# A change to a kernel

A Trainium2 kernel in raw Bass. Each change is traced through the code before it is run; then its result is given, and at the end why.

## The inputs

From the reference program:

~~~python
D_MODEL = 1024
BATCH = 1
SEQ = 256
DEPTH = 2
CHUNK = 64
D_MIX = D_MODEL
D_LRU = D_MIX // 2
LRU_BLOCKS = 8
LRU_BLOCK = D_LRU // LRU_BLOCKS
CONV_WIDTH = 4
LRU_C = 8.0
D_ATTN = D_MIX - D_LRU
HEAD_DIM = 64
N_Q_HEADS = D_ATTN // HEAD_DIM
N_KV_HEADS = 2
Q_PER_KV = N_Q_HEADS // N_KV_HEADS
D_KV = N_KV_HEADS * HEAD_DIM
WINDOW = 128
WINDOW_CHUNKS = WINDOW // CHUNK
BAND = WINDOW_CHUNKS * CHUNK
ROT_DIM = HEAD_DIM // 4
ROPE_THETA = 500000.0
MASK_VALUE = -1e30
OFF_GATE = D_LRU
OFF_Q = 2 * D_LRU
OFF_K = OFF_Q + D_ATTN
OFF_V = OFF_K + D_KV
D_IN = OFF_V + D_KV
D_FF = 2816
N_EXPERTS = 8
TOP_K = 2
D_FF_EXPERT = 2816
MOE_BLOCK = 256
N_DENSE = (DEPTH + 1) // 2
N_MOE = DEPTH // 2
DEEPNORM_ALPHA = (2 * DEPTH) ** 0.25
DEEPNORM_BETA = (8 * DEPTH) ** -0.25
LN_EPS = 1e-5
kernel_name = 'hybrid_rglru_swa_moe_deepnorm'
F32 = jnp.float32
~~~

The reference program's inputs, by name, type and shape:

~~~text
x: float32 [1, 256, 1024]
ln1_g: float32 [2, 1024]
ln1_b: float32 [2, 1024]
w_in: float32 [2, 1024, 1792]
conv_w: float32 [2, 4, 512]
conv_b: float32 [2, 512]
lru_wa: float32 [2, 8, 64, 64]
lru_ba: float32 [2, 512]
lru_wx: float32 [2, 8, 64, 64]
lru_bx: float32 [2, 512]
lru_lambda: float32 [2, 512]
attn_sink: float32 [2, 8]
w_out: float32 [2, 1024, 1024]
ln2_g: float32 [2, 1024]
ln2_b: float32 [2, 1024]
ffn_w_gate: float32 [1, 1024, 2816]
ffn_w_up: float32 [1, 1024, 2816]
ffn_w_down: float32 [1, 2816, 1024]
router_w: float32 [1, 1024, 8]
router_b: float32 [1, 8]
exp_w_gate: float32 [1, 8, 1024, 2816]
exp_w_up: float32 [1, 8, 1024, 2816]
exp_w_down: float32 [1, 8, 2816, 1024]
~~~

## The kernel

This version passes the check below. Parts that the changes do not touch are left out, as marked.

~~~python
from contextlib import ExitStack
import numpy as np
import concourse.bass as bass
from concourse import mybir
F32 = mybir.dt.float32
F32R = mybir.dt.float32r
I32 = mybir.dt.int32
U32 = mybir.dt.uint32
ALU = mybir.AluOpType
ACT = mybir.ActivationFunctionType
AX = mybir.AxisListType.X
P = 128
T = 256
NT = T // P
D = 1024
KT = D // P
DEPTH = 2
# ... lines 18 to 28 left out
NE = 8
ALPHA = float((2 * DEPTH) ** 0.25)
# ... lines 31 to 36 left out
MIXP = 11
FFP = 3 * NCH
# ... lines 39 to 54 left out
GATHER_AFTER = {17: 0, 20: 1}
# ... lines 56 to 63 left out
FIRST_GATHER_AFTER = {25: 0, 28: 1}
NTAB = NJ + EXTRA + 1
# ... lines 66 to 68 left out
WARM = {"start": 8, "mixer": 2, "dense": 12, "last_mixer": 3, "tile": 4, "tile2": 7, "split": 3, "rank": 7,
# ... lines 70 to 73 left out
class Steps:
    def __init__(self, eng, sem):
        self.eng, self.sem, self.base, self.k = eng, sem, 0, 0
    def link(self, ins):
        self.mark(ins)
        self.settle()
    def mark(self, ins):
        self.k += 1
        ins.then_inc(self.sem, 1)
    def settle(self):
        self.eng.wait_ge(self.sem, self.base + self.k)
def build(nc, W, x_d, par_d, wbd_d, gb_d, cst_d, rt_d, out_d):
    with ExitStack() as ctx:
        def sb(name, shape, dt=F32):
            return ctx.enter_context(nc.sbuf_tensor(name, shape, dt))
        def sem(name):
            return ctx.enter_context(nc.semaphore(name))
        raw = sb("raw", [P, RING, PW])
        whi = sb("whi", [P, SPLIT, PW], F32R)
        wlo = sb("wlo", [P, SPLIT, PW], F32R)
        x = sb("x", [P, NT, D])
        with nc.sbuf_tensor("ah", [P, KT * T], F32R) as ah:
            pass
        xgh = sb("xgh", [P, KT, P], F32R)
        xg = sb("xg", [P, KT, NARROW])
        hT = sb("hT", [P, 2, 2 * P])
        al = sb("al", [P, KT * T], F32R)
        hth = sb("hth", [P, NT, FC], F32R)
        htl = sb("htl", [P, NT, FC], F32R)
        ident = sb("ident", [P, P])
        par = sb("par", [P, DEPTH, PARW])
        cs = sb("cs", [P, NT, 2, ROT])
        nsp = sb("nsp", [P, 5, DEPTH, CT])
        sm = sb("sm", [P, 4, 16])
        bnst = sb("bnst", [P, NT, 2, 6])
        mv = sb("mv", [P, NT, 2])
        rstd = sb("rstd", [P, NT])
        eps = sb("eps", [P, 1])
        extra_i = sb("extra_i", [P, 1], I32)
        jobs_i = sb("jobs_i", [P, NTAB], I32)
# ... lines 114 to 120 stand in the diff
        he = sb("he", [P, FC])
        yh = sb("yh", [P, D], F32R)
        yl = sb("yl", [P, D], F32R)
        xT = sb("xT", [P, KT, T])
        tabs = sb("tabs", [P, 688])
        acc = sb("acc", [P, NT, D])
        gbx = sb("gbx", [P, 2, D])
        xTh = ah[:, :].rearrange("p (k t) -> p k t", k=KT)
        xTl = al[:, :].rearrange("p (k t) -> p k t", k=KT)
        xgl = al[:, 0:KT * P].rearrange("p (k s) -> p k s", k=KT)
        def region(first, n, pat=None, **kw):
            r = scr[:, first:first + n]
            return r.rearrange(pat, **kw) if pat else r
        wbd = region(0, 1024, pat="p (g c n) -> p g c n", g=2, c=CT)
        avec = region(0, 1024, pat="p (c t) -> p c t", c=CT)
        up = region(1024, 1040, pat="p (c t) -> p c t", c=CT)
        tmp = region(1024, 1024, pat="p (c t) -> p c t", c=CT)
        uc = region(2064, 1024, pat="p (c t) -> p c t", c=CT)
        ri = region(3088, 2048, pat="p (g c t) -> p g c t", g=2, c=CT)
        pt = region(3088, 2048, pat="p (b r q) -> p b r q", b=4, r=4)
        gel = region(5136, 1024, pat="p (c t) -> p c t", c=CT)
        qkv = region(6160, 1536, pat="p (t n) -> p t n", t=NT)
        kd = region(7696, 512, pat="p (t g n) -> p t g n", t=NT, g=NKV)
        pr = region(6160, 2048, pat="p (b r k) -> p b r k", b=4, r=4)
        gb = region(6160, 2048, pat="p (a n) -> p a n", a=2)
        qT = region(8208, 1024, pat="p (r t) -> p r t", r=4)
        ropa = region(8208, 320, pat="p (t h n) -> p t h n", t=NT, h=10)
        ropb = region(8528, 320, pat="p (t h n) -> p t h n", t=NT, h=10)
# ... lines 149 to 160 stand in the diff
        lg = small(0, 16, "p (t e) -> p t e", t=NT)
        mx8 = small(16, 16, "p (t e) -> p t e", t=NT)
        ix8 = small(32, 16, "p (t e) -> p t e", t=NT)
        ixf = small(48, 16, "p (t e) -> p t e", t=NT)
        oh = small(64, 32, "p (a t e) -> p a t e", a=2, t=NT)
        mk = small(96, 16, "p (t e) -> p t e", t=NT)
        tw = small(112, 8, "p (a t) -> p a t", a=4)
        wt_e = small(120, 16, "p (t e) -> p t e", t=NT)
        ps_e = small(136, 16, "p (t e) -> p t e", t=NT)
        wt = small(152, 2 * (NTAB + 1), "p (t e) -> p t e", t=NT)
        ps_ = small(188, 2 * NTAB, "p (t e) -> p t e", t=NT)
        wc = small(224, 2)
# ... lines 173 to 178 stand in the diff
            return tabs[:, first:first + NTAB * NE].rearrange("p (j e) -> p j e", j=NTAB)
        key, rank, small_e, job, cap = (tab(NE * i) for i in range(5))
        more1, more2, more, at1, at2 = (tab(NE * i) for i in range(5, 10))
        off, part, ej = (tab(80 + 20 * i, NTAB) for i in range(3))
        in0, in1, in2, prod = (grid(140 + NTAB * NE * i) for i in range(4))
        pairs = tab(140 + 3 * NTAB * NE, NE * NE).rearrange("p (e f) -> p e f", e=NE)
# ... lines 185 to 188 left out
        bank = ctx.enter_context(nc.psum_tensor("bank", [P, 8, 512], F32))
# ... lines 190 to 201 left out
        rt_in = sem("rt_in")
        warm_rdy = sem("warm_rdy")
        x_rdy = sem("x_rdy")
        xT_ps = sem("xT_ps")
# ... lines 206 to 224 left out
        s_ps = sem("s_ps")
        s_max = sem("s_max")
        s_exp = sem("s_exp")
        es_rdy = sem("es_rdy")
# ... lines 229 to 235 stand in the diff
        pt_ps = sem("pt_ps")
        pt_sb = sem("pt_sb")
        o_ps = sem("o_ps")
        wc_rdy = sem("wc_rdy")
# ... lines 240 to 243 left out
        var_rdy = sem("var_rdy")
        std_rdy = sem("std_rdy")
# ... lines 246 to 276 left out
        dve_step = sem("dve_step")
# ... lines 278 to 282 left out
        def xbank(t, g):
            return 6 * t + g
        @block.sync
        def _(sp):
# ... lines 287 to 327 left out
            for n in range(2):
                sp.wait_ge(x_rdy, 2 * (2 * DEPTH - 1) * NT + n + 1)
# ... lines 330 to 333 left out
        def _(pool):
# ... lines 335 to 337 left out
            def low(p):
                for h in range(2):
                    pool.wait_ge(hi_rdy, 2 * p + h + 1)
                    nc.gpsimd.tensor_tensor(wlo[:, p % SPLIT, h * HW:(h + 1) * HW], raw[:, p % RING, h * HW:(h + 1) * HW],
                                            whi[:, p % SPLIT, h * HW:(h + 1) * HW].bitcast(F32),
                                            ALU.subtract).then_inc(pool_lo, 1)
            def job_tables():
# ... lines 345 to 347 left out
                G = nc.gpsimd
# ... lines 349 to 401 left out
                for t in range(NT):
                    link(G.tensor_tensor(prod, in0, rows(ps_e[:, t]), ALU.mult))
                    total(part, prod, prod)
                    ins = G.tensor_tensor(ps_[:, t], part, off, ALU.add)
                    if t == NT - 1:
                        ins.then_inc(tab_rdy, 1)
# ... lines 408 to 413 left out
                for t in range(NT):
                    link(G.tensor_tensor(prod, in0, rows(wt_e[:, t]), ALU.mult))
                    total(part, prod, prod)
                    ins = G.tensor_copy(wt[:, t, 1:NTAB + 1], part)
                    if t == NT - 1:
                        ins.then_inc(tab_rdy, 1)
                    else:
                        link(ins)
            for l in range(DEPTH):
                if l:
                    pool.wait_ge(x_rdy, 4 * l * NT)
                pool.dma_start(scr[:, 0:1024], wbd_d[l]).then_inc(wbd_in, 16)
                if l == DEPTH - 1:
                    pool.wait_ge(ylru_rdy, 2 * DEPTH)
                    pool.dma_start(rtab[:], rt_d).then_inc(rt_in, 16)
                pool.wait_ge(pt_ps, 4 * (l + 1))
                pool.dma_start(gb.rearrange("p a n -> p (a n)"), gb_d[2 * l]).then_inc(gb_in, 16)
                if l == 0:
                    low(POOL_PIECES[0])
                pool.wait_ge(x_rdy, 2 * NT * (2 * l + 1))
                if l == 0:
                    pool.dma_start(gb.rearrange("p a n -> p (a n)"), gb_d[1]).then_inc(gb_in, 16)
# ... lines 436 to 446 left out
        def _(pe):
# ... lines 448 to 452 left out
            def transpose_x(ph, t):
                for g in range(2):
                    if ph == 0:
                        pe.wait_ge(x_in[t], 16)
                        pe.wait_ge(ident_in, 16)
                    else:
                        pe.wait_ge(x_rdy, 2 * (NT * (ph - 1) + t) + g + 1)
                    for k in range(4):
                        last = nc.tensor.transpose(bank[:, xbank(t, g), k * P:(k + 1) * P],
                                                   x[:, t, (4 * g + k) * P:(4 * g + k + 1) * P], ident[:])
                    last.then_inc(xT_ps, 1)
            def keep_warm(n, b, src=ah[:, 4 * T:4 * T + 512]):
                for _ in range(n):
                    nc.tensor.matmul(bank[:, b, :], src[:, 0:P], src, start=True, stop=True)
            def split_ready(ph, t, g):
                pe.wait_ge(xTl_rdy, 4 * ph + 2 * t + g + 1)
# ... lines 469 to 472 left out
            def mixer(l):
                p0 = l * (MIXP + FFP)
# ... lines 475 to 566 left out
                for j in range(2):
                    pe.wait_ge(yl_rdy, 4 * l + j + 1)
                    for t in range(NT):
                        down(p0 + 7 + j, heads(j), j == 0, False, t)
                for b in range(4):
                    pe.wait_ge(p_rdy, 4 * l + b + 1)
                    for r in range(4):
                        last = nc.tensor.transpose(bank[:, SB[b], r * P:(r + 1) * P], pr[:, b, r, :], ident[:])
                    last.then_inc(pt_ps, 1)
                for g in range(NKV):
                    for t in range(NT):
                        for s in range(2):
                            if g == 0:
                                pe.wait_ge(pt_sb, 4 * l + 2 * t + s + 1)
                            for half, v in ((0, ve), (1, vo)):
                                dst = bank[s * HD:(s + 1) * HD, g, :].rearrange("p (r t) -> p r t", r=2)
                                c0 = t * P + half * CH
                                last = nc.tensor.matmul(dst[:, :, c0:c0 + CH], v[:, t, g * HD:(g + 1) * HD],
# ... lines 585 to 590 stand in the diff
                        down(p0 + 7 + j, heads(j), False, j == 3, t)
            def down(p, act_t, first, last_piece, t):
                for k in range(2):
                    piece(p, k)
# ... lines 595 to 722 left out
            def between(i, J, wide, wide_before, wide_after, first, last):
# ... lines 724 to 744 left out
                halves = FIRST_GATHER_AFTER if first else GATHER_AFTER
# ... lines 746 to 779 left out
            def narrow_job(J, n, wide_before, wide_after):
# ... lines 781 to 785 left out
                def turn_h(c):
                    pe.wait_ge(h_rdy, J * NCH + (NT * NCH + c + 1))
                    for n in range(2):
                        last = nc.tensor.matmul(bank[n * NARROW:(n + 1) * NARROW, 6, 0:P],
                                                he[:, n * NARROW:(n + 1) * NARROW], ident[:], start=True, stop=True)
                    last.then_inc(hT_ps, 1)
                for i, (kind, c) in enumerate(FFORDER):
# ... lines 793 to 803 left out
                            last.then_inc(freed, 1)
                        if i == T_MID and h == 0:
                            turn_h(NCH - 1)
                    if i in T_AFTER:
# ... lines 808 to 839 stand in the diff
            dense()
# ... lines 841 to 846 stand in the diff
                if J == NJ - 2:
                    extra = pe.value_load(extra_i[0:1, 0:1], min_val=0, max_val=EXTRA)
                if CLASSES[J] == "W":
                    wide_job(J, J // 2, J == 0)
                else:
# ... lines 852 to 863 left out
        def _(act):
            act.dma_start(ident[:], cst_d[:, 0:P]).then_inc(ident_in, 16)
            def hi_half(p, h):
# ... lines 867 to 872 left out
                nc.scalar.activation(whi[:, p % SPLIT, h * HW:(h + 1) * HW], raw[:, p % RING, h * HW:(h + 1) * HW],
                                     ACT.Copy).then_inc(hi_rdy, 1)
            def hi(p):
                for h in range(2):
                    hi_half(p, h)
            def split_x(ph, t):
                for g in range(2):
                    act.wait_ge(xT_ps, 4 * ph + 2 * t + g + 1)
                    nc.scalar.activation(xTh[:, 4 * g:4 * g + 4, t * P:(t + 1) * P],
                                         bank[:, xbank(t, g), :].rearrange("p (k t) -> p k t", k=4),
                                         ACT.Copy).then_inc(xTh_rdy, 1)
            def std(ph, split):
                if ph % 2:
                    nc.scalar.activation(junk[:, ph:ph + 1], ident[:, 0:1], ACT.Sqrt)
                for t in range(NT):
                    act.wait_ge(var_rdy, NT * ph + t + 1)
                    if ph == 0:
                        act.wait_ge(eps_rdy, 1)
# ... lines 891 to 902 stand in the diff
                    split_x(0, 0)
                    hi_half(0, 0)
                    split_x(0, 1)
                    hi_half(0, 1)
                    hi(1)
                    act.wait_ge(nsp_rdy, 1)
                    nc.scalar.activation(nsp[:, 2], nsp[:, 1], ACT.Exp, scale=-1.0).then_inc(nsp_e, 1)
                hi(p0 + 2)
                def rows_out(j, b, o):
                    act.wait_ge(used, 2 * (p0 + j + 1))
                    nc.scalar.activation(qkv[:, :, o * 256:(o + 1) * 256],
                                         bank[:, b, :].rearrange("p (t n) -> p t n", t=NT),
                                         ACT.Copy).then_inc(qkv_sb, 1)
                    hi(p0 + j + 3)
                def sigmoids(cp):
                    for g in range(2):
                        b = cp if g == 0 else 7 - cp
                        act.wait_ge(gate_ps, 4 * l + 2 * cp + g + 1)
                        for c in range(2):
                            o = TAPS * CT + (1 + g) * CT + 2 * cp + c
                            last = nc.scalar.activation(ri[:, g, 2 * cp + c, :], bank[:, b, c * T:(c + 1) * T],
# ... lines 924 to 926 left out
                for j in range(2):
                    act.wait_ge(used, 2 * (p0 + j + 2))
                    nc.scalar.activation(up[:, 2 * j:2 * j + 2, TAPS:TAPS + T],
                                         bank[:, j, :].rearrange("p (c t) -> p c t", c=2), ACT.Copy).then_inc(u_sb, 1)
# ... lines 931 to 943 left out
                def gelu(j):
                    act.wait_ge(used, 2 * (p0 + 6 + j))
# ... lines 946 to 948 left out
                for b in range(2):
                    act.wait_ge(qT_ps, 3 * l + b + 1)
                    nc.scalar.activation(qT[:, 2 * b:2 * b + 2, :], bank[:, 3 + b, :].rearrange("p (r t) -> p r t", r=2),
                                         ACT.Copy).then_inc(qT_sb, 1)
                act.wait_ge(qT_ps, 3 * l + 3)
                nc.scalar.activation(kT[:, :, CH:CH + T], bank[:, 2, :].rearrange("p (g t) -> p g t", g=NKV),
                                     ACT.Copy).then_inc(qT_sb, 1)
                act.wait_ge(v_rdy, l + 1)
                nc.scalar.activation(ri[:, 0], tmp[:], ACT.Sqrt).then_inc(sq_rdy, 1)
                gelu(0)
                act.wait_ge(used, 2 * (p0 + 7))
                for g in range(2):
                    act.wait_ge(ylru_rdy, 2 * l + g + 1)
                    nc.scalar.activation(xTh[:, 2 * g:2 * g + 2, :], tmp[:, 2 * g:2 * g + 2, :],
                                         ACT.Copy).then_inc(yh_rdy, 1)
                    if g == 0:
                        gelu(1)
                hi(p0 + 8)
                for b in range(4):
                    act.wait_ge(s_max, 5 * l + b + 1)
                    for r in range(4):
                        n = 4 * b + r
                        last = nc.scalar.activation(pr[:, b, r, :], bank[:, SB[b], r * P:(r + 1) * P], ACT.Exp,
                                                    bias=sm[:, 1, n:n + 1], scale=0.125, accum_out=sm[:, 2, n:n + 1])
# ... lines 973 to 976 left out
                hi(p0 + 9)
                for b in range(4):
                    act.wait_ge(pt_ps, 4 * l + b + 1)
                    nc.scalar.activation(pt[:, b], bank[:, SB[b], :].rearrange("p (r q) -> p r q", r=4),
                                         ACT.Copy).then_inc(pt_sb, 1)
                for g in range(2):
                    act.wait_ge(o_ps, 2 * l + g + 1)
                    nc.scalar.activation(xTh[:, 4 + 2 * g:6 + 2 * g, :],
                                         bank[:, g, :].rearrange("p (r t) -> p r t", r=2), ACT.Copy).then_inc(yh_rdy, 1)
# ... lines 986 to 993 stand in the diff
                    nc.scalar.activation(hbuf[c % 2][0], bank[:, 6:8, 0:FC], ACT.Copy).then_inc(hTh_rdy, 1)
                nc.scalar.activation(junk[:, 4:5], ident[:, 0:1], ACT.Silu)
                for i in range(FFP):
                    if i == 0:
                        act.wait_ge(gu0_ps, 1)
                        nc.scalar.activation(hs[:, 0, :], bank[:, 0, 0:FC], ACT.Silu).then_inc(silu_rdy, 1)
                    if i in H_AT:
                        c = H_AT[i]
                        act.wait_ge(used, 2 * (MIXP + STEP[("B", c)] + 1))
# ... lines 1003 to 1008 left out
                    hi_half(MIXP + i + 2, 0)
                    if i == T_MID:
                        high_h(NCH - 1)
                    hi_half(MIXP + i + 2, 1)
                std(1, True)
            mixer(0)
            dense()
            mixer(1)
# ... lines 1017 to 1022 stand in the diff
                for b in range(2):
                    act.wait_ge(xg_ps, 2 * J + b + 1)
                    nc.scalar.activation(xgh[:, 4 * b:4 * b + 4], bank[:, 4 + b, :].rearrange("p (k s) -> p k s", k=4),
                                         ACT.Copy).then_inc(xgh_rdy, 1)
            def rows_narrow(J):
                act.wait_ge(xg_ps, 2 * J + 1)
                nc.scalar.activation(xg[:, 0:4, :], bank[:, 4, :].rearrange("p (k s) -> p k s", k=4)[:, :, 0:NARROW],
                                     ACT.Copy).then_inc(xga_sb, 1)
            def expert_split(J, n, i, h):
# ... lines 1032 to 1035 left out
                nc.scalar.activation(whi[:, q % SPLIT, h * HW:(h + 1) * HW], raw[:, i % RING, h * HW:(h + 1) * HW],
                                     ACT.Copy).then_inc(hi_rdy, 1)
            def copy_ST(J):
                act.wait_ge(st_ps, J + 1)
                nc.scalar.activation(ST[:], bank[:, 7, 0:2 * P].rearrange("p (t n) -> p t n", t=NT),
                                     ACT.Copy).then_inc(st_sb, 1)
            def y_high(J, wide_before):
                if wide_before:
                    nc.scalar.activation(yh[:], bank[:, 2:4, :].rearrange("p b n -> p (b n)"), ACT.Copy).then_inc(yh_sb, 1)
                else:
                    nc.scalar.activation(yh[:, 0:512], bank[:, 2, :], ACT.Copy).then_inc(yh_sb, 1)
            def wide_job(J, n, first):
                def high_h(c):
                    act.wait_ge(hT_ps, NCH + J * NCH + c + 1)
                    nc.scalar.activation(hth[:, c % 2, :], bank[:, 6, 0:FC], ACT.Copy).then_inc(hTh_rdy, 1)
# ... lines 1051 to 1073 left out
            def narrow_job(J, n, wide_before, next_wide):
                if not wide_before:
                    rows_narrow(J)
                def turned(c):
                    act.wait_ge(hT_ps, J * NCH + (NCH + c + 1))
                    nc.scalar.activation(hT[:, c % 2, 0:P], bank[:, 6, 0:P], ACT.Copy).then_inc(hT_sb, 1)
# ... lines 1080 to 1116 left out
            nc.scalar.activation(y32, bank[:, 2, :], ACT.Copy).then_inc(y_tail, 1)
            nc.scalar.activation(junk[:, 3:4], ident[:, 0:1], ACT.Sqrt)
            for t in range(NT):
                act.wait_ge(mean_last, t + 1)
                nc.scalar.activation(dump.rearrange("p (b n) -> p b n", b=2), bank[:, LB[2 * t]:LB[2 * t] + 2, :],
                                     ACT.Square, bias=mv[:, t, 0:1], accum_out=mv[:, t, 1:2]).then_inc(ss_last, 1)
                act.wait_ge(ss_last, t + 1)
                nc.scalar.activation(rstd[:, t:t + 1], mv[:, t, 1:2], ACT.Sqrt, bias=eps[:, 0:1],
                                     scale=1.0 / D).then_inc(std_rdy, 1)
            act.wait_ge(rs_rdy, 1)
            for n in range(2):
                act.wait_ge(xc_rdy, n + 1)
                nc.scalar.activation(acc[:, 0, n * 512:(n + 1) * 512], bank[:, LB[n], :], ACT.Copy,
                                     scale=rstd[:, 0:1]).then_inc(xs_rdy, 1)
# ... lines 1131 to 1134 left out
        def _(dve):
            chain = Steps(dve, dve_step)
            link = chain.link
            V = nc.vector
            def lo_half(p, h):
# ... lines 1140 to 1143 left out
                V.tensor_tensor(wlo[:, p % SPLIT, h * HW:(h + 1) * HW], raw[:, p % RING, h * HW:(h + 1) * HW],
                                whi[:, p % SPLIT, h * HW:(h + 1) * HW].bitcast(F32),
                                ALU.subtract).then_inc(lo_rdy, 3 if after_pool else 1)
# ... lines 1147 to 1149 left out
            def split_x(ph, t):
                for g in range(2):
                    dve.wait_ge(xTh_rdy, 4 * ph + 2 * t + g + 1)
                    V.tensor_tensor(xTl[:, 4 * g:4 * g + 4, t * P:(t + 1) * P],
# ... lines 1154 to 1173 stand in the diff
                        chain.mark(V.bn_stats(bnst[:, t, n, :], y))
                    chain.settle()
                    V.bn_aggr(mv[:, t, :], bnst[:, t].rearrange("p a b -> p (a b)")).then_inc(var_rdy, 1)
# ... lines 1177 to 1189 stand in the diff
                residual(1)
                if ph < 2:
                    split_x(ph + 1, 0)
                stats(1)
# ... lines 1194 to 1201 stand in the diff
                link(V.tensor_scalar(nsp[:, 0], lam, -1.0, None, ALU.mult))
                V.tensor_tensor(nsp[:, 1], nsp[:, 0], lam, ALU.max).then_inc(nsp_rdy, 1)
            def softplus_series():
                dve.wait_ge(nsp_e, 1)
# ... lines 1206 to 1218 left out
            def mixer(l):
                p0 = l * (MIXP + FFP)
                pl = par[:, l, :]
                if l == 0:
                    V.memset(ah[:, 4 * T:4 * T + 512].bitcast(F32), 0.0).then_inc(warm_rdy, 1)
                    V.memset(eps[:], EPS).then_inc(eps_rdy, 1)
# ... lines 1225 to 1228 left out
                dve.wait_ge(dve_step, chain.base + chain.k)
# ... lines 1230 to 1240 left out
                for j in range(2):
                    dve.wait_ge(u_sb, 2 * l + j + 1)
                    for tap in range(TAPS):
                        for c in (2 * j, 2 * j + 1):
                            w = pl[:, tap * CT + c:tap * CT + c + 1]
                            src = up[:, c, 1 + tap:1 + tap + T]
                            if tap == 0:
                                V.tensor_scalar(uc[:, c, :], src, w, pl[:, TAPS * CT + c:TAPS * CT + c + 1],
                                                ALU.mult, ALU.add).then_inc(chain.sem, 1)
                                chain.k += 1
                            else:
                                dve.wait_ge(chain.sem, chain.base + chain.k - 1)
                                ins = V.scalar_tensor_tensor(uc[:, c, :], src, w, uc[:, c, :], ALU.mult, ALU.add)
                                if tap == TAPS - 1:
                                    ins.then_inc(uc_rdy, 1)
                                    if c % 2 == 0:
                                        dve.wait_ge(chain.sem, chain.base + chain.k)
                                else:
                                    ins.then_inc(chain.sem, 1)
# ... lines 1260 to 1286 left out
                def low_y(g):
                    dve.wait_ge(yh_rdy, 4 * l + g + 1)
                    V.tensor_tensor(xTl[:, 2 * g:2 * g + 2, :], tmp[:, 2 * g:2 * g + 2, :],
                                    xTh[:, 2 * g:2 * g + 2, :].bitcast(F32), ALU.subtract).then_inc(yl_rdy, 1)
                dve.wait_ge(sq_rdy, l + 1)
                link(V.tensor_tensor(ri[:, 1], ri[:, 1], ri[:, 0], ALU.mult))
                for g in range(2):
                    for c in (2 * g, 2 * g + 1):
                        V.tensor_tensor_scan(tmp[:, c, :], avec[:, c, :], ri[:, 1, c, :], 0.0, ALU.mult,
                                             ALU.add).then_inc(chain.sem, 1)
# ... lines 1297 to 1299 left out
                    dve.wait_ge(chain.sem, chain.base + chain.k)
# ... lines 1301 to 1304 left out
                for b in range(4):
                    if b == 1:
                        low_y(1)
                        lo(p0 + 8)
# ... lines 1309 to 1313 left out
                    link(V.tensor_reduce(m, sc, AX, ALU.max))
                    link(V.scalar_tensor_tensor(m, m, 0.125, sink[:, 4 * b:4 * b + 4], ALU.mult, ALU.max))
                    V.tensor_scalar(sm[:, 1, 4 * b:4 * b + 4], m, -1.0, None, ALU.mult).then_inc(s_max, 1)
                V.tensor_tensor(sm[:, 3, :], sink, sm[:, 0, :], ALU.subtract).then_inc(s_max, 1)
                dve.wait_ge(es_rdy, l + 1)
                for b in range(4):
                    dve.wait_ge(s_exp, 4 * l + b + 1)
                    d = sm[:, 2, 4 * b:4 * b + 4]
                    link(V.tensor_tensor(d, d, sm[:, 3, 4 * b:4 * b + 4], ALU.add))
                    link(V.reciprocal(d, d))
# ... lines 1324 to 1336 stand in the diff
                    hh, hl = hbuf[c % 2]
                    V.tensor_tensor(hl, bank[:, 6:8, 0:FC], hh.bitcast(F32), ALU.subtract).then_inc(hTl_rdy, 1)
                for i in range(FFP):
                    tiles = [0] if i == 0 else [] if i not in H_AT else range(0 if H_AT[i] else 1, NT)
# ... lines 1341 to 1345 left out
                    if MIXP + i + 2 in POOL_PIECES:
                        continue
                    lo_half(MIXP + i + 2, 0)
                    if i == T_MID:
                        low_h(NCH - 1)
                    lo_half(MIXP + i + 2, 1)
# ... lines 1352 to 1362 stand in the diff
            for t in range(NT):
                chain.mark(V.max_index(ix8[:, t, :].bitcast(U32), mx8[:, t, :], lg[:, t, :]))
            chain.settle()
            V.tensor_tensor(tw[:, 0, :], mx8[:, :, 1], mx8[:, :, 0], ALU.subtract).then_inc(tw_in, 1)
            link(V.tensor_copy(ixf[:], ix8[:].bitcast(U32)))
            ids = iota[:, 0:NE].unsqueeze(1).unsqueeze(1).broadcast_to([P, 2, NT, NE])
            picks = ixf[:, :, 0:2].rearrange("p t a -> p a t").unsqueeze(3).broadcast_to([P, 2, NT, NE])
            link(V.tensor_tensor(oh[:], ids, picks, ALU.is_equal))
# ... lines 1371 to 1376 stand in the diff
                dve.wait_ge(cnt_ps, 1)
                link(V.tensor_copy(cnt, bank[:, 2, 0:NE]))
                dve.wait_ge(tw_e, 1)
                link(V.tensor_scalar(tw[:, 2, :], tw[:, 1, :], 1.0, None, ALU.add))
                link(V.reciprocal(tw[:, 2, :], tw[:, 2, :]))
                link(V.tensor_tensor(tw[:, 3, :], tw[:, 1, :], tw[:, 2, :], ALU.mult))
                for t in range(NT):
                    link(V.tensor_scalar(wt_e[:, t], oh[:, 0, t, :], tw[:, 2, t:t + 1], None, ALU.mult))
                    ins = V.scalar_tensor_tensor(wt_e[:, t], oh[:, 1, t, :], tw[:, 3, t:t + 1], wt_e[:, t],
                                                 ALU.mult, ALU.add)
                    if t == NT - 1:
                        ins.then_inc(cnt_rdy, 1)
                    else:
                        link(ins)
            def one_hot(places, n):
                for t in range(NT):
                    ins = V.tensor_scalar(S[:, t, 0:n], iota[:, 0:n], places[t], None, ALU.is_equal)
                ins.then_inc(S_rdy, 1)
            def rows_wide(J, n):
                for b in range(2):
                    dve.wait_ge(xgh_rdy, 2 * n + b + 1)
                    V.tensor_tensor(xgl[:, 4 * b:4 * b + 4], bank[:, 4 + b, :].rearrange("p (k s) -> p k s", k=4),
                                    xgh[:, 4 * b:4 * b + 4].bitcast(F32), ALU.subtract).then_inc(xgl_rdy, 1)
# ... lines 1400 to 1407 left out
            def expert_split(n, i, h):
                q = STREAM + n * FFP + i
                dve.wait_ge(hi_rdy, 2 * q + h + 1)
                V.tensor_tensor(wlo[:, q % SPLIT, h * HW:(h + 1) * HW], raw[:, i % RING, h * HW:(h + 1) * HW],
                                whi[:, q % SPLIT, h * HW:(h + 1) * HW].bitcast(F32), ALU.subtract).then_inc(lo_rdy, 1)
            def y_low(J, wide_before):
                dve.wait_ge(yh_sb, J)
                if wide_before:
                    V.tensor_tensor(yl[:], bank[:, 2:4, :].rearrange("p b n -> p (b n)"), yh[:].bitcast(F32),
                                    ALU.subtract).then_inc(yl_sb, 1)
                else:
                    V.tensor_tensor(yl[:, 0:512], bank[:, 2, :], yh[:, 0:512].bitcast(F32),
                                    ALU.subtract).then_inc(yl_sb, 1)
            def wide_job(J, n, first):
# ... lines 1422 to 1424 left out
                def low_h(c):
                    dve.wait_ge(hTh_rdy, NCH + n * NCH + c + 1)
                    V.tensor_tensor(htl[:, c % 2, :], bank[:, 6, 0:FC], hth[:, c % 2, :].bitcast(F32),
                                    ALU.subtract).then_inc(hTl_rdy, 1)
# ... lines 1429 to 1451 left out
            def narrow_job(J, n, wide_before, next_wide, weight, places):
# ... lines 1453 to 1470 left out
                        t, g = ACC_AT[i]
                        add_up(J * 4 + (2 * t + g - 3), t, g, 4 + g, weight[t])
                if next_wide:
                    for i in range(2):
                        for h in range(2):
                            expert_split(n + 1, i, h)
            one_hot([ps_e[:, t, FIRST:FIRST + 1] for t in range(NT)], WIDE)
            tables()
            rows_wide(0, 0)
            lo(STREAM + 1)
            dve.wait_ge(acc0_rdy, NT)
            for J in range(NJ):
                if J == 1:
                    dve.wait_ge(tab_rdy, 3)
# ... lines 1485 to 1490 left out
            c0 = chain.k
            LINKS = 2
            with dve.If(extra > 0):
                with dve.Fori(0, extra) as x_:
                    chain.base, chain.k = x_ * LINKS + c0, 0
                    link(V.tensor_copy(wc.unsqueeze(2), wt[:, :, bass.ds(x_ + NJ, 1)]))
                    link(V.tensor_copy(pc.unsqueeze(2), ps_[:, :, bass.ds(x_ + NJ, 1)]))
                    narrow_job(x_ + NJ, x_ + NJ // 2, False, False, [wc[:, t:t + 1] for t in range(NT)],
                               [pc[:, t:t + 1] for t in range(NT)])
                    assert chain.k == LINKS
            chain.sem, chain.base, chain.k = dve_tail, 0, 0
            V.tensor_copy(wc.unsqueeze(2), wt[:, :, bass.ds(extra + NJ, 1)]).then_inc(wc_rdy, 1)
# ... lines 1503 to 1515 left out
            for t in range(NT):
                dve.wait_ge(std_rdy, NT * 3 + t + 1)
                V.reciprocal(rstd[:, t:t + 1], rstd[:, t:t + 1]).then_inc(rs_rdy, 1)
                for n in range(2):
                    y = bank[:, LB[2 * t + n], :]
                    ins = V.scalar_tensor_tensor(y, y, mv[:, t, 0:1], gbx[:, 0, n * 512:(n + 1) * 512],
                                                 ALU.add, ALU.mult)
                    if t == 0:
                        ins.then_inc(xc_rdy, 1)
# ... lines 1525 to 1528 left out
            for n in range(2):
                V.scalar_tensor_tensor(acc[:, 1, n * 512:(n + 1) * 512], bank[:, LB[2 + n], :], rstd[:, 1:2],
                                       gbx[:, 1, n * 512:(n + 1) * 512], ALU.mult, ALU.add).then_inc(x_rdy, 1)
def pack_weights(v):
    W = np.empty((NPIECE, P, PW), np.float32)
    at = 0
# ... lines 1535 to 1563 left out
def kernel(**inputs):
# ... lines 1565 to 1571 left out
    for l in range(DEPTH):
        cols = [v["conv_w"][l].reshape(TAPS * CT, P), v["conv_b"][l].reshape(CT, P), v["lru_ba"][l].reshape(CT, P),
                v["lru_bx"][l].reshape(CT, P), v["lru_lambda"][l].reshape(CT, P)]
        par[:, l, 0:CHANW] = np.concatenate(cols, 0).T
        s = v["attn_sink"][l].reshape(4, 2).T.reshape(8)
        par[:, l, CHANW:CHANW + 8] = s
        par[:, l, CHANW + 8:CHANW + 16] = s
        for g, name in enumerate(("lru_wa", "lru_wx")):
# ... lines 1580 to 1582 left out
    gb = np.empty((2 * DEPTH, P, 2, D), np.float32)
    for l in range(DEPTH):
        for a in range(2):
            gb[2 * l + a, :, 0] = v[f"ln{a + 1}_g"][l]
            gb[2 * l + a, :, 1] = v[f"ln{a + 1}_b"][l]
    cst = np.zeros((P, P + 64), np.float32)
    cst[:, 0:P] = np.eye(P)
    inv = (500000.0 ** (-np.arange(0, ROT, 2, dtype=np.float32) / np.float32(ROT))).astype(np.float32)
    ang = (np.arange(T, dtype=np.float32)[:, None] * inv[None, :]).reshape(NT, P, ROT // 2)
# ... lines 1592 to 1603 stand in the diff
    arrays = {k: np.ascontiguousarray(a) for k, a in arrays.items()}
    aps = [nc.dram_tensor(k, a.shape, F32, kind="ExternalInput").ap() for k, a in arrays.items()]
    out = nc.dram_tensor("out_d", (NT, P, D), F32, kind="ExternalOutput").ap()
    build(nc, *aps, out)
    r = run(nc, [arrays], core_ids=[0])
    return r.results[0]["out_d"].reshape(1, T, D)
~~~

## The check

Each version is built for the chip and then run in the instruction-level simulator with its race detector on. The run must end, and the outputs must be finite and agree with the reference within bounds. A version can fail by a data race, a semaphore race, a deadlock, NaN or inf, wrong values, a read of memory that it has not written, or a refusal by the build. The simulator fills memory that was never written with NaN and refuses most reads of bytes that still belong to an earlier tile. The race detector takes semaphore waits and drains, with what follows from them, as order. Queue order serves between TensorE's matmuls and transposes, except in the row-tile case below; on another engine it does not order a compute instruction's write after an earlier compute instruction's read, whatever the distance. It also counts as data races, when nothing orders them, two engines on one PSUM bank and 32-partition quadrant, reads included; two matmuls from different row tiles of one tiling mode into one bank and quadrant; and two Pool instructions in which different Q7 cores both read or both write the same 16 partitions, the cores being counted from each operand's start partition. A wait on an engine's compute instruction covers its earlier compute instructions. Most reads of SBUF or PSUM bytes last written under another tensor's name are refused, padding included.

## Change 1, to the kernel above

~~~diff
--- before.py
+++ after.py
@@ -114,7 +114,7 @@
         junk = sb("junk", [P, 9])
         with nc.sbuf_tensor("scr", [P, 10384], F32) as scr:
             pass
-        rtab = sb("rtab", [P, 3 * P + KT * NE + NE])
+        rtab = sb("rtab", [P, 3 * P + KT * NE + NE + 2 * KT])
         msc = sb("msc", [P, 272])
         S = sb("S", [P, NT, P])
         ST = sb("ST", [P, NT, P], F32R)
@@ -149,12 +149,17 @@
         kT = region(9232, 640, pat="p (g t) -> p g t", g=NKV)
         vo = region(9872, 256, pat="p (t n) -> p t n", t=NT)
         ve = region(10128, 256, pat="p (t n) -> p t n", t=NT)
+        sums = region(1024, 2048, pat="p (t n) -> p t n", t=NT)
         hs = region(0, NT * FC, pat="p (t n) -> p t n", t=NT)
         tri = rtab[:, 0:P]
         ones = rtab[:, P:2 * P]
         iota = rtab[:, 2 * P:3 * P]
         rw = rtab[:, 3 * P:3 * P + KT * NE]
-        rb = rtab[:, 3 * P + KT * NE:]
+        rb = rtab[:, 3 * P + KT * NE:3 * P + KT * NE + NE]
+        gcol = rtab[:, 3 * P + KT * NE + NE:3 * P + KT * NE + NE + KT]
+        bcol = rtab[:, 3 * P + KT * NE + NE + KT:]
+        rwb = tabs[:, 0:KT * NE]
+        fold = tabs[:, KT * NE:KT * NE + 2 * NE]
         def small(first, n, pat=None, **kw):
             r = msc[:, first:first + n]
             return r.rearrange(pat, **kw) if pat else r
@@ -173,6 +178,7 @@
         pc = small(226, 2)
         cnt = small(228, NE)
         far = small(240, 16, "p (t e) -> p t e", t=NT)
+        folded = small(256, 16, "p (a e) -> p a e", a=2)
         def tab(first, n=NE):
             return tabs[:, first:first + n]
         def grid(first):
@@ -229,7 +235,11 @@
         y0_ps = sem("y0_ps")
         eps_rdy = sem("eps_rdy")
         xTa_rdy = sem("xTa_rdy")
-        xTb_rdy = sem("xTb_rdy")
+        sum_rdy = sem("sum_rdy")
+        sum_sb = sem("sum_sb")
+        fold_rdy = sem("fold_rdy")
+        fold_ps = sem("fold_ps")
+        fold_sb = sem("fold_sb")
         yh_sb = sem("yh_sb")
         acc0_rdy = sem("acc0_rdy")
         p_rdy = sem("p_rdy")
@@ -585,6 +595,9 @@
                                                         pt[:, 2 * t + s, 2 * g:2 * g + 2, half * CH:(half + 1) * CH],
                                                         start=True, stop=True)
                     last.then_inc(o_ps, 1)
+                if l:
+                    pe.wait_ge(fold_rdy, 1)
+                    nc.tensor.matmul(bank[:, 7, 0:2 * NE], ones, fold, start=True, stop=True).then_inc(fold_ps, 1)
                 for t in range(NT):
                     for j in range(2, 4):
                         pe.wait_ge(yl_rdy, 4 * l + j + 1)
@@ -808,32 +821,33 @@
                         turn_h(T_AFTER[i])
                     between(i, J, False, wide_before, wide_after, False, not wide_after)
             def router():
+                def turn_sums(t):
+                    for g in range(2):
+                        pe.wait_ge(sum_sb, 2 * t + g + 1)
+                        for k in range(4 * g, 4 * g + 4):
+                            last = nc.tensor.transpose(bank[:, xbank(t, g), (k % 4) * P:(k % 4 + 1) * P],
+                                                       sums[:, t, k * P:(k + 1) * P], ident[:])
+                        last.then_inc(xT_ps, 1)
                 def logits(t):
                     for g in range(2):
-                        if t == 1 and g == 1:
-                            pe.wait_ge(xTb_rdy, 1)
-                        else:
-                            pe.wait_ge(xTa_rdy, 2 * t + g + 1)
+                        pe.wait_ge(xTa_rdy, 2 * t + g + 1)
                         for k in range(4 * g, 4 * g + 4):
-                            last = nc.tensor.matmul(bank[:, 3, (3 + t) * NE:(4 + t) * NE], xT[:, k, t * P:(t + 1) * P],
+                            last = nc.tensor.matmul(bank[:, 0, t * NE:(t + 1) * NE], xT[:, k, t * P:(t + 1) * P],
                                                     rw[:, k * NE:(k + 1) * NE], start=k == 0, stop=k == KT - 1)
                     last.then_inc(lg_ps, 1)
                 idle = htl[:, :, :].rearrange("p t n -> p (t n)")
+                turn_sums(0)
                 keep_warm(WARM["last_mixer"], 6)
-                transpose_x(3, 0)
-                pe.wait_ge(rt_in, 16)
-                keep_warm(WARM["tile"], 3, idle)
+                turn_sums(1)
                 logits(0)
-                keep_warm(WARM["tile2"], 6, idle)
-                transpose_x(3, 1)
-                keep_warm(WARM["split"], 4, idle)
+                keep_warm(WARM["split"], 1, idle)
                 logits(1)
-                keep_warm(WARM["rank"], 4)
+                keep_warm(WARM["rank"], 1)
                 pe.wait_ge(mk_rdy, 1)
                 nc.tensor.matmul(bank[:, 3, 0:NE], tri, mk[:, 0, :], start=True, stop=True)
                 nc.tensor.matmul(bank[:, 3, NE:2 * NE], ones, mk[:, 0, :], start=True, stop=False)
                 nc.tensor.matmul(bank[:, 3, NE:2 * NE], tri, mk[:, 1, :], start=False, stop=True).then_inc(pos_ps, 1)
-                keep_warm(WARM["slots"], 4)
+                keep_warm(WARM["slots"], 1)
                 nc.tensor.matmul(bank[:, 2, 0:NE], ones, mk[:, 0, :], start=True, stop=False)
                 nc.tensor.matmul(bank[:, 2, 0:NE], ones, mk[:, 1, :], start=False, stop=True).then_inc(cnt_ps, 1)
             mixer(0)
@@ -841,6 +855,7 @@
             mixer(1)
             router()
             pe.wait_ge(S_rdy, 1)
+            pe.wait_ge(x_rdy, 2 * (2 * DEPTH - 1) * NT)
             gather(0, WIDE)
             gather(1, WIDE)
             for J in range(NJ):
@@ -891,12 +906,20 @@
                     nc.scalar.activation(rstd[:, t:t + 1], mv[:, t, 1:2], ACT.Sqrt, bias=eps[:, 0:1]).then_inc(std_rdy, 1)
                     if split and ph < 2:
                         split_x(ph + 1, t)
-                    if ph == 2:
-                        for g in range(2 - t):
-                            act.wait_ge(xT_ps, 12 + 2 * t + g + 1)
-                            nc.scalar.activation(xT[:, 4 * g:4 * g + 4, t * P:(t + 1) * P],
-                                                 bank[:, xbank(t, g), :].rearrange("p (k t) -> p k t", k=4),
-                                                 ACT.Copy).then_inc(xTa_rdy, 1)
+            def copy_sums(t):
+                for n in range(2):
+                    act.wait_ge(sum_rdy, 2 * t + n + 1)
+                    nc.scalar.activation(sums[:, t, n * 512:(n + 1) * 512], bank[:, 2 + 2 * t + n, :],
+                                         ACT.Copy).then_inc(sum_sb, 1)
+            def last_std(t):
+                act.wait_ge(var_rdy, NT * 2 + t + 1)
+                nc.scalar.activation(rstd[:, t:t + 1], mv[:, t, 1:2], ACT.Sqrt, bias=eps[:, 0:1]).then_inc(std_rdy, 1)
+            def copy_xT(t):
+                for g in range(2):
+                    act.wait_ge(xT_ps, 12 + 2 * t + g + 1)
+                    nc.scalar.activation(xT[:, 4 * g:4 * g + 4, t * P:(t + 1) * P],
+                                         bank[:, xbank(t, g), :].rearrange("p (k t) -> p k t", k=4),
+                                         ACT.Copy).then_inc(xTa_rdy, 1)
             def mixer(l):
                 p0 = l * (MIXP + FFP)
                 if l == 0:
@@ -986,8 +1009,20 @@
                 for j in range(2):
                     hi(p0 + 10 + j)
                 nc.scalar.activation(junk[:, 2 * l:2 * l + 1], ident[:, 0:1], ACT.Sqrt)
+                if l == 0:
+                    hi(p0 + 12)
+                    std(0, True)
+                    return
+                act.wait_ge(fold_ps, 1)
+                nc.scalar.activation(folded.rearrange("p a e -> p (a e)"), bank[:, 7, 0:2 * NE],
+                                     ACT.Copy).then_inc(fold_sb, 1)
+                copy_sums(0)
                 hi(p0 + 12)
-                std(2 * l, True)
+                last_std(0)
+                copy_sums(1)
+                copy_xT(0)
+                last_std(1)
+                copy_xT(1)
             def dense():
                 def high_h(c):
                     act.wait_ge(hT_ps, c + 1)
@@ -1017,6 +1052,7 @@
             nc.scalar.activation(junk[:, 6:7], ident[:, 0:1], ACT.Exp)
             act.wait_ge(tw_in, 1)
             nc.scalar.activation(tw[:, 1, :], tw[:, 0, :], ACT.Exp).then_inc(tw_e, 1)
+            act.wait_ge(x_rdy, 2 * (2 * DEPTH - 1) * NT)
             for t in range(NT):
                 nc.scalar.activation(acc[:, t, :], x[:, t, :], ACT.Copy, scale=ALPHA).then_inc(acc0_rdy, 1)
             def rows_wide(J, n):
@@ -1154,20 +1190,26 @@
                                     bank[:, xbank(t, g), :].rearrange("p (k t) -> p k t", k=4),
                                     xTh[:, 4 * g:4 * g + 4, t * P:(t + 1) * P].bitcast(F32),
                                     ALU.subtract).then_inc(xTl_rdy, 1)
-            def copy_x(t):
-                dve.wait_ge(xT_ps, 12 + 2 * t + 2)
-                V.tensor_copy(xT[:, 4:8, t * P:(t + 1) * P],
-                              bank[:, xbank(t, 1), :].rearrange("p (k t) -> p k t", k=4)).then_inc(xTb_rdy, 1)
             def norm(ph, last_piece):
                 def halves(t):
                     return [(bank[:, 2 + 2 * t + n, :], slice(n * 512, (n + 1) * 512)) for n in range(2)]
+                def x_half(t, n):
+                    y, at = halves(t)[n]
+                    V.scalar_tensor_tensor(x[:, t, at], y, rstd[:, t:t + 1], gb[:, 1, at],
+                                           ALU.mult, ALU.add).then_inc(x_rdy, 1)
                 def residual(t):
                     if t == 0:
                         dve.wait_ge(y0_ps, ph + 1)
                     else:
                         dve.wait_ge(used, 2 * last_piece)
                     for y, at in halves(t):
-                        chain.mark(V.scalar_tensor_tensor(y, x[:, t, at], ALPHA, y, ALU.mult, ALU.add))
+                        ins = V.scalar_tensor_tensor(y, x[:, t, at], ALPHA, y, ALU.mult, ALU.add)
+                        if ph == 2:
+                            ins.then_inc(sum_rdy, 1)
+                        else:
+                            chain.mark(ins)
+                    if ph == 2:
+                        dve.wait_ge(sum_rdy, 2 * t + 2)
                 def stats(t):
                     chain.settle()
                     for n, (y, at) in enumerate(halves(t)):
@@ -1177,13 +1219,14 @@
                 def scale(t):
                     dve.wait_ge(var_rdy, NT * ph + t + 1)
                     dve.wait_ge(gb_in, 16 * (ph + 1))
+                    if ph == 2:
+                        dve.wait_ge(sum_sb, 2 * t + 2)
                     for y, at in halves(t):
                         chain.mark(V.scalar_tensor_tensor(y, y, mv[:, t, 0:1], gb[:, 0, at], ALU.subtract, ALU.mult))
                     dve.wait_ge(std_rdy, NT * ph + t + 1)
                     link(V.reciprocal(rstd[:, t:t + 1], rstd[:, t:t + 1]))
-                    for y, at in halves(t):
-                        V.scalar_tensor_tensor(x[:, t, at], y, rstd[:, t:t + 1], gb[:, 1, at],
-                                               ALU.mult, ALU.add).then_inc(x_rdy, 1)
+                    for n in range(1 if ph == 2 and t == NT - 1 else 2):
+                        x_half(t, n)
                 residual(0)
                 stats(0)
                 scale(0)
@@ -1194,8 +1237,7 @@
                 scale(1)
                 if ph < 2:
                     split_x(ph + 1, 1)
-                else:
-                    copy_x(1)
+                return x_half
             def softplus():
                 dve.wait_ge(par_in, 16)
                 lam = par[:, :, TAPS * CT + 3 * CT:TAPS * CT + 4 * CT]
@@ -1324,13 +1366,26 @@
                     V.tensor_tensor(pr[:, b], pr[:, b], d.unsqueeze(2).broadcast_to([P, 4, P]),
                                     ALU.mult).then_inc(p_rdy, 1)
                 lo(p0 + 9)
+                if l:
+                    dve.wait_ge(rt_in, 16)
+                    w3 = rw.rearrange("p (k e) -> p k e", k=KT)
+                    b3 = rwb.rearrange("p (k e) -> p k e", k=KT)
+                    chain.mark(V.tensor_tensor(b3, w3, bcol.unsqueeze(2).broadcast_to([P, KT, NE]), ALU.mult))
+                    link(V.tensor_tensor(w3, w3, gcol.unsqueeze(2).broadcast_to([P, KT, NE]), ALU.mult))
+                    for at, part_ in ((0, rw), (1, rwb)):
+                        chain.mark(V.tensor_reduce(fold[:, at * NE:(at + 1) * NE],
+                                                   part_.rearrange("p (k e) -> p e k", k=KT), AX, ALU.add))
+                    chain.settle()
+                    link(V.tensor_scalar(fold[:, 0:NE], fold[:, 0:NE], -1.0, None, ALU.mult))
+                    V.scalar_tensor_tensor(fold[:, NE:2 * NE], rb, 1.0 / P, fold[:, NE:2 * NE], ALU.mult,
+                                           ALU.add).then_inc(fold_rdy, 1)
                 for g in range(2):
                     dve.wait_ge(yh_rdy, 4 * l + 3 + g)
                     V.tensor_tensor(xTl[:, 4 + 2 * g:6 + 2 * g, :], bank[:, g, :].rearrange("p (r t) -> p r t", r=2),
                                     xTh[:, 4 + 2 * g:6 + 2 * g, :].bitcast(F32), ALU.subtract).then_inc(yl_rdy, 1)
                 for j in range(2):
                     lo(p0 + 10 + j)
-                norm(2 * l, p0 + MIXP)
+                return norm(2 * l, p0 + MIXP)
             def dense():
                 def low_h(c):
                     dve.wait_ge(hTh_rdy, c + 1)
@@ -1352,11 +1407,16 @@
                 norm(1, MIXP + FFP)
             mixer(0)
             dense()
-            mixer(1)
+            x_half = mixer(1)
+            dve.wait_ge(fold_sb, 1)
             dve.wait_ge(lg_ps, NT)
-            dve.wait_ge(rt_in, 16)
-            link(V.tensor_tensor(lg[:], bank[:, 3, 3 * NE:5 * NE].rearrange("p (t e) -> p t e", t=NT),
-                                 rb.unsqueeze(1).broadcast_to([P, NT, NE]), ALU.add))
+            for t in range(NT):
+                chain.mark(V.scalar_tensor_tensor(lg[:, t], folded[:, 0], mv[:, t, 0:1], bank[:, 0, t * NE:(t + 1) * NE],
+                                                  ALU.mult, ALU.add))
+            chain.settle()
+            for t in range(NT):
+                chain.mark(V.scalar_tensor_tensor(lg[:, t], lg[:, t], rstd[:, t:t + 1], folded[:, 1], ALU.mult, ALU.add))
+            chain.settle()
             for t in range(NT):
                 chain.mark(V.max(mx8[:, t, :], lg[:, t, :]))
             chain.settle()
@@ -1371,6 +1431,7 @@
             V.tensor_tensor(mk[:], oh[:, 0], oh[:, 1], ALU.add).then_inc(mk_rdy, 1)
             dve.wait_ge(mk_rdy, 1)
             link(V.tensor_scalar(far[:], mk[:], -BIG, BIG, ALU.mult, ALU.add))
+            x_half(NT - 1, 1)
             dve.wait_ge(pos_ps, 1)
             link(V.tensor_tensor(ps_e, bank[:, 3, 0:2 * NE].rearrange("p (t e) -> p t e", t=NT), far[:], ALU.add))
             def tables():
@@ -1592,12 +1653,15 @@
     tab = cst[:, P:].reshape(P, NT, 2, 2, ROT // 2)
     for a, fn in enumerate((np.cos, np.sin)):
         tab[:, :, a] = fn(ang).transpose(1, 0, 2)[:, :, None, :]
-    rt = np.zeros((P, 3 * P + KT * NE + NE), np.float32)
+    rt = np.zeros((P, 3 * P + KT * NE + NE + 2 * KT), np.float32)
     rt[:, 0:P] = np.triu(np.ones((P, P)), 1)
     rt[:, P:2 * P] = 1.0
     rt[:, 2 * P:3 * P] = np.arange(P)
     rt[:, 3 * P:3 * P + KT * NE] = v["router_w"][0].reshape(KT, P, NE).transpose(1, 0, 2).reshape(P, KT * NE)
-    rt[:, 3 * P + KT * NE:] = v["router_b"][0]
+    rt[:, 3 * P + KT * NE:3 * P + KT * NE + NE] = v["router_b"][0]
+    for a, name in enumerate(("ln1_g", "ln1_b")):
+        at = 3 * P + KT * NE + NE + a * KT
+        rt[:, at:at + KT] = v[name][DEPTH - 1].reshape(KT, P).T
     nc = bacc.Bacc("TRN2", target_bir_lowering=False, num_devices=1)
     arrays = {"W": W, "x_d": x, "par_d": par, "wbd_d": wbd.reshape(DEPTH, P, 1024),
               "gb_d": gb.reshape(2 * DEPTH, P, 2 * D), "cst_d": cst, "rt_d": rt}
~~~

### Trace

1. The diff, hunk by hunk.
- `rtab` grows by 16 columns, from 456 to 472.
- New views: `sums` = `scr[:, 1024:3072]`, `gcol`, `bcol`, `rwb` = `tabs[:, 0:64]`, `fold` = `tabs[:, 64:80]`, `folded` = `msc[:, 256:272]`.
- `xTb_rdy` is removed; `sum_rdy`, `sum_sb`, `fold_rdy`, `fold_ps`, `fold_sb` are added.
- PE mixer, l=1: a fold matmul into `bank[:, 7, 0:16]`.
- PE router: `turn_sums` replaces `transpose_x(3, t)`; logits move to bank 0; the `rt_in` wait goes; the `keep_warm` calls on bank 4 move to bank 1; a wait `x_rdy >= 12` precedes `gather`.
- ACT: `copy_sums`, `last_std`, `copy_xT`, the `folded` copy, and a wait `x_rdy >= 12` before `acc`.
- DVE: at ph=2 `residual` signals `sum_rdy`, `scale` waits for `sum_sb`, `x_half(1, 1)` is deferred; a fold block; new logits formula.
- Host: `rt` gains the gamma and beta columns.

2. Shapes and arithmetic. `folded` ends at 272, the size of `msc`; `far` ends at 256. `fold` ends at 80 of 688. The logits become rstd·(s·W′ − mean·ΣW′) + Σ(βW) + rb with W′ = γW. `fold[:, 0:NE]` is negated; `rb` times 1/P summed over 128 partitions gives `rb`. `rt[:, at:at + KT] = v[name][DEPTH - 1].reshape(KT, P).T` puts channel k·128+p at [p, k], matching `rw`. `rstd` is already inverted by `link(V.reciprocal(...))` in `scale`. The formula agrees with the reference.

3. Fold block on DVE. `b3` reads `w3`, and the next instruction overwrites `w3` in place with only `chain.mark` between them, with no settle. Is this a write after an earlier read on one engine? The lines are `chain.mark(V.tensor_tensor(b3, w3, bcol..., ALU.mult))` and then `link(V.tensor_tensor(w3, w3, gcol..., ALU.mult))`. `mark` does `self.k += 1` and `ins.then_inc(self.sem, 1)`, and emits no wait. `link` builds its argument first, so the second instruction is emitted before `settle` emits `wait_ge`. The DVE stream is: wait `rt_in >= 16`, read `rw` into `rwb`, read and write `rw`, wait `dve_step`. No wait or drain stands between the read of `rtab[:, 384:448]` and its overwrite. The check states that on an engine other than TensorE queue order does not order a write after an earlier read, whatever the distance. This pair is an unordered read and write of the same SBUF bytes, on every schedule, in DVE `mixer(1)`.

4. Does anything come before that point? The block runs only for `if l:`. For l=0, DVE `norm(0)` emits the same stream as before: ph≠2 keeps `chain.mark`, and `range(2)` gives both `x_half` calls. ACT l=0 emits `hi(p0 + 12)` and `std(0, True)` as before. Pool loads `rtab` after `ylru_rdy >= 4`, which DVE raises ahead of the fold block, so `rt_in >= 16` can be met. The pair of step 3 is reached. The sizes of `scr` and of the tensors laid over it are fixed by printed lines only in part; `rtab` grows by 64 bytes per partition, and the total cannot be formed.

5. Rest of the fold block. The two reduces read `rw` and `rwb` after the settle of `link`, whose count covers both marks. They write disjoint halves of `fold`; `chain.settle()` precedes the negation, whose `link` precedes the last instruction. `fold_rdy` = 1 follows. PE waits `fold_rdy >= 1`, which carries the `rt_in` order for `ones`, `rw` and `tri`, so the removed PE wait is replaced. Whether the bytes of `tabs` overlap live `scr` data in mixer 1 depends on allocation: `tabs` is declared after `scr` is closed, behind `rtab`, `msc`, `S`, `ST`, lines left out, `he`, `yh`, `yl`, `xT`. `yh`, `yl` and `xT` alone give 4096 floats; the full offset cannot be formed.

6. Deadlock in the fold hand-over? PE order: `o_ps` increments, wait `fold_rdy`, fold matmul, wait `yl_rdy >= 7`. DVE order: `p_rdy`, `lo(p0 + 9)`, fold block, then waits `yh_rdy >= 7`, which needs ACT's copy after `o_ps`. The fold block precedes that wait, so no cycle forms. ACT waits `fold_ps` after `hi(p0 + 11)`; PE issues the fold matmul before the `down` pieces that follow, so this wait is met.

7. Bank 7. If `SB` holds bank 7, its last reader is ACT's `pt` copy, and PE has waited `pt_sb` up to 4l+4 = 8 in the g=0 loop. ACT reads bank 7 after `fold_ps`. The next PE write is `turn_sums(1)` with `xbank(1, 1)` = 7 behind `sum_sb >= 4`, an ACT increment later than the `folded` copy. The bank is ordered.

8. Banks 2 to 5 at ph=2, t=0. DVE `residual(0)` writes banks 2 and 3 and raises `sum_rdy` to 1 and 2, then waits `sum_rdy >= 2`. ACT `copy_sums(0)` waits `sum_rdy >= 1` and reads bank 2, then `sum_rdy >= 2` and reads bank 3. DVE goes on to `stats(0)`, where `V.bn_stats(bnst[:, t, n, :], y)` reads banks 2 and 3. Does DVE wait for ACT first? `dve.wait_ge(sum_sb, 2 * t + 2)` stands in `scale`, after `stats`. ACT's reads depend only on `sum_rdy`. So ACT's read and DVE's read of bank 2, on all quadrants, are unordered, and the same holds for bank 3. The Trainium skill, page "PSUM — Partial Sum Buffer", states that a ScalarE read with a VectorE read on one bank and quadrant raises the collision error, and the check counts reads. This is a second data race; t=1 repeats it on banks 4 and 5.

9. Remaining places. `xT_ps` stands at 12 after phases 0 to 2; `turn_sums` raises it to 16, and `copy_xT` waits 13 to 16. `logits(0)` writes bank 0 after `xTa_rdy >= 1`, ACT's read of bank 0; `keep_warm` on bank 1 follows `xTa_rdy >= 2`. DVE reads bank 0 after `lg_ps >= 2`. `x_rdy` reaches 11 in `scale(1)` and 12 at the deferred `x_half(1, 1)`; PE and ACT wait for 12. `keep_warm(WARM["last_mixer"], 6)` precedes the bank 6 transposes on the same TensorE queue. `x_half(1, 1)` reads bank 5 and `gb`; whether Pool's later lines touch `gb` is left out.

10. Weighing. Two unordered pairs are certain from printed lines: the read of `rw` followed by its in-place overwrite on DVE (step 3), met first, and the ACT and DVE reads of banks 2 to 5 (step 8), met later in the same mixer. No deadlock or refusal was found ahead of them. The version is expected to fail by a data race.

Verdict before the run: it fails with a data race (chance of passing: 3 in 100).

### Result

The version failed with a data race.

~~~text
PsumBankConflict: PSUM bank conflict (core 0): DVE READ(bank) and the earlier Activation READ(bank) both use PSUM bank 2, partitions 0-31, and nothing orders them: the earlier instruction is Activation instruction #275 and engine DVE is only synchronized with Activation instructions through #272.
Prior Instruction I-9547 : ACT Activation wait:S[sum_rdy]>=1 out=[dt.float32@scr_set+1024:[[10384, 128], [1, 512]]] in=[dt.float32@bank_set+1024:[[4096, 128], [1, 512]], 0, 1, 0] func=ActivationFunctionType.Copy  update:S[sum_sb]++1
Current Instruction I-11572 : DVE BNStats wait:S[dve_step]>=164 out=[dt.float32@bnst_set:[[24, 128], [1, 6]]] in=[dt.float32@bank_set+1024:[[4096, 128], [1, 512]]]  update:S[dve_step]++1
~~~

## Trying a fix

Step 8 found this fault: Activation I-9547 is `copy_sums(0)` on bank 2, and DVE I-11572 is its `V.bn_stats`, emitted before `scale` waits for `sum_sb`. The wait must precede `stats`, for both tiles. Step 3's unordered overwrite of `w3` is the other slip; it needs a settled `b3`.

~~~diff
--- before.py
+++ after.py
@@ -1211,4 +1211,5 @@
                     if ph == 2:
                         dve.wait_ge(sum_rdy, 2 * t + 2)
+                        dve.wait_ge(sum_sb, 2 * t + 2)
                 def stats(t):
                     chain.settle()
@@ -1220,6 +1221,4 @@
                     dve.wait_ge(var_rdy, NT * ph + t + 1)
                     dve.wait_ge(gb_in, 16 * (ph + 1))
-                    if ph == 2:
-                        dve.wait_ge(sum_sb, 2 * t + 2)
                     for y, at in halves(t):
                         chain.mark(V.scalar_tensor_tensor(y, y, mv[:, t, 0:1], gb[:, 0, at], ALU.subtract, ALU.mult))
@@ -1371,5 +1370,5 @@
                     w3 = rw.rearrange("p (k e) -> p k e", k=KT)
                     b3 = rwb.rearrange("p (k e) -> p k e", k=KT)
-                    chain.mark(V.tensor_tensor(b3, w3, bcol.unsqueeze(2).broadcast_to([P, KT, NE]), ALU.mult))
+                    link(V.tensor_tensor(b3, w3, bcol.unsqueeze(2).broadcast_to([P, KT, NE]), ALU.mult))
                     link(V.tensor_tensor(w3, w3, gcol.unsqueeze(2).broadcast_to([P, KT, NE]), ALU.mult))
                     for at, part_ in ((0, rw), (1, rwb)):
~~~

`sum_sb` reaches 2 and 4 only after ACT has read banks 2, 3 and then 4, 5, so statistics and in-place scaling follow those reads. `copy_sums(1)` needs `last_std(0)`, whose `var_rdy` comes from `stats(0)`, before the second wait, so no cycle forms. `link` adds a wait but no count or space. What remains is a hidden fault in the left-out lines, in tensors laid over `scr`, or in the folded logits; passing is likely. Chance of passing: 80 in 100.

The patched version passed the check.

The run confirms that the patched version passes; it was not run on a chip. The patch cures the fault by ordering ACT's reads before DVE's. It gives up the overlap of `bn_stats` on a tile's first bank with ACT's copy of the second. No run tested the `link` on `b3` alone, so "the other slip; it needs a settled `b3`" is not proven: the failing run passed those lines and reported bank 2.

## Why change 1 failed

The rule comes from the message and the Trainium skill, page "PSUM — Partial Sum Buffer": accesses by two engines to one bank and quadrant must be ordered, reads included. The earlier kernel has the same `bn_stats`, but ACT did not read those banks between `residual` and `stats` there. A chip would be harmed when the reads overlap: that page reports status 1004 and wrong read data (not run for this kernel).

The trace in hindsight. Step 10 ranked a cause first that the run did not report: it called the `w3` overwrite "certain" and "met first". DVE had passed those lines when the run stopped at bank 2. The check's wording on a write after a read supports step 3, yet the failing run reported no such race; no printed line says why, and nothing follows for the chip. The patched version settles the pair as well, so its pass does not decide whether that was needed. Step 8 decided the case, naming the engines, the bank and the late `sum_sb` wait. Step 5 also places left-out lines between `ST` and `he`; lines 114 to 120 all stand in the diff and `he` follows them, so the one size missing there is `FC`. Steps 4, 5, 7 and 9 rested partly on left-out lines; the build accepted the space, the fold block ran, and the patched version passed.

To carry over. When a change gives a second engine a read of a PSUM bank, list every access of the first engine to the same bank and quadrants after the hand-over signal, reads included, and check that each is ordered against the new read, here by a wait on the new reader before the first of them and not only before the overwrite.
